# A change to a kernel

A Trainium2 kernel in raw Bass. Each change is traced through the code before it is run; then its result is given, and at the end why.

## The inputs

From the reference program:

~~~python
D_MODEL = 1024
BATCH = 1
SEQ = 1024
DEPTH = 2
GRID_W = 64
CTX_LEN = 256
ROPE_THETA = 10000.0
Q_BLOCK = 128
EPS = 1e-6
HALF_WIDTH = D_MODEL // 2
A_HEAD_DIM = 64
A_HEADS = HALF_WIDTH // A_HEAD_DIM
A_KV_HEADS = 2
A_WIDTH = A_HEADS * A_HEAD_DIM
A_KV_WIDTH = A_KV_HEADS * A_HEAD_DIM
B_HEAD_DIM = 128
B_HEADS = HALF_WIDTH // B_HEAD_DIM
B_WIDTH = B_HEADS * B_HEAD_DIM
B_CONV = 3
B_CHUNK = 128
IN_EVEN = A_WIDTH + 2 * A_KV_WIDTH + 4 * B_WIDTH + 4 * B_HEADS
MIX_EVEN = A_WIDTH + B_WIDTH
C_HEAD_DIM = 64
C_V_DIM = 2 * C_HEAD_DIM
C_HEADS = HALF_WIDTH // C_V_DIM
C_WIDTH = C_HEADS * C_V_DIM
D_HEADS = 4
D_Q_LORA = 256
D_KV_LORA = 128
D_NOPE = 64
D_ROPE = 32
D_V_DIM = HALF_WIDTH // D_HEADS
D_WIDTH = D_HEADS * D_V_DIM
IN_ODD = 3 * C_WIDTH + D_Q_LORA + D_KV_LORA + D_ROPE
MIX_ODD = C_WIDTH + D_WIDTH
N_EXPERTS = 32
N_GROUPS = 4
TOP_K = 2
D_EXPERT = 512
MOE_BLOCK = 128
kernel_name = "hybrid_gqa_mlstm_diffattn_mla_moe_prefix_dit"
~~~

The reference program's inputs, by name, type and shape:

~~~text
x: float32 [1, 1024, 1024]
c: float32 [1, 1024]
ctx: float32 [1, 256, 1024]
c_ctx: float32 [1024]
w_ada: float32 [2, 1024, 6144]
b_ada: float32 [2, 6144]
g_mix: float32 [2, 1024]
g_ffn: float32 [2, 1024]
e_w_in: float32 [1, 1024, 2832]
e_w_out: float32 [1, 1024, 1024]
e_g_q: float32 [1, 64]
e_g_k: float32 [1, 64]
e_conv_w: float32 [1, 3, 1024]
e_conv_b: float32 [1, 1024]
e_b_gates: float32 [1, 16]
e_g_h: float32 [1, 512]
o_w_in: float32 [1, 1024, 1952]
o_w_out: float32 [1, 1024, 1024]
o_g_qc: float32 [1, 64]
o_g_kc: float32 [1, 64]
o_lam: float32 [1, 4, 64]
o_g_sub: float32 [1, 128]
o_g_cq: float32 [1, 256]
o_w_uq: float32 [1, 256, 384]
o_g_ckv: float32 [1, 128]
o_w_ukv: float32 [1, 128, 768]
o_g_qd: float32 [1, 96]
o_g_kd: float32 [1, 96]
w_router: float32 [1024, 32]
b_router: float32 [32]
w1: float32 [2, 32, 1024, 512]
w3: float32 [2, 32, 1024, 512]
w2: float32 [2, 32, 512, 1024]
~~~

## The kernel

This version passes the check below. Parts that the changes do not touch are left out, as marked.

~~~python
import math
from contextlib import ExitStack
import numpy as np
import concourse.bass as bass
from concourse import mybir
F32 = mybir.dt.float32
I32 = mybir.dt.int32
U32 = mybir.dt.uint32
F32R = mybir.dt.float32r
ALU = mybir.AluOpType
ACT = mybir.ActivationFunctionType
AX = mybir.AxisListType
P = 128
D = 1024
KD = D // P
SEQ, CTX = 1024, 256
T = SEQ + CTX
NT, NTC = T // P, CTX // P
NTL = NT - NTC
# ... lines 20 to 22 left out
AH, AD, AKV = 8, 64, 2
# ... lines 24 to 26 left out
CH, CD, CV = 4, 64, 128
# ... lines 28 to 32 left out
NE, NG, DE = 32, 4, 512
PER = NE // NG
HALF = P // 2
UNIT = 32
MAXB = 2 * T // UNIT + 2 * NE - 3
AHEAD = 4
# ... lines 39 to 70 left out
    for _ in range(3):
# ... lines 72 to 81 left out
COL_C, COL_CC, COL_GMIX, COL_GFFN, COL_CW, COL_CB = 0, 8, 16, 32, 48, 72
COLS_B = 80
V_SH1, V_SC1, V_G1, V_SH2, V_SC2, V_G2 = range(6)
# ... lines 85 to 97 left out
        mm = pe.matmul(ps[:, (at + m) * 2:(at + m) * 2 + 2], row[:, m * P:(m + 1) * P], L.pick[:, :], start=True, stop=True)
    mm.then_inc(done, 1)
def ada_load(eng, A, q, dst, done):
    layer, col = q // (NCHUNK // 2), q % (NCHUNK // 2) * 512
# ... lines 102 to 111 left out
def modulation(nc, g, A, L):
    with nc.cleanup_on_exit():
# ... lines 114 to 126 left out
        turned, tanh_done, silu_done, picked = (nc.alloc_semaphore(n) for n in ("turned", "tanh_done", "silu_done", "picked"))
        x_sq = nc.alloc_semaphore("mod_x_sq")
        mod_mm, row_out, mod_turned = (nc.alloc_semaphore("mod_" + n) for n in ("mm", "row_out", "turned"))
# ... lines 130 to 132 left out
            def _(sp):
                sp.dma_start(rows_a[:, :], A["b_ada"].rearrange("l (a p) -> (l a) p", p=P)).then_inc(vec_in, 16)
                for at, name, pat in ((COL_C, "c", "a (k p) -> (a k) p"), (COL_CC, "c_ctx", "(k p) -> k p"),
                                      (COL_GMIX, "g_mix", "a (k p) -> (a k) p"), (COL_GFFN, "g_ffn", "a (k p) -> (a k) p"),
                                      (COL_CW, "e_conv_w", "a w (k p) -> (a w k) p"), (COL_CB, "e_conv_b", "a (k p) -> (a k) p")):
                    src = A[name].rearrange(pat, p=P)
                    sp.dma_start(rows_b[at:at + src.shape[0], :], src).then_inc(vec_in, 16)
                sp.dma_start(g.consts[:, :], A["consts"]).then_inc(const_in, 16)
                for b in range(EARLY):
                    ada_load(sp, A, b, wa[b], w_in[b])
                    if b == 1:
                        for h in range(2):
                            sp.dma_start(L.x[:, h, :], A["ctx"][0, h * P:(h + 1) * P, :]).then_inc(L.x_in[h], 16)
                for name, dst in g.broadcasts:
                    sp.dma_start(dst, A[name].partition_broadcast(P)).then_inc(L.rest_in, 16)
                sp.dma_start(g.rope[:, :, :], A["rope"].rearrange("(t p) r -> p t r", p=P)).then_inc(L.rest_in, 16)
                for at, (a, b), group in W_COLUMNS:
                    sp.dma_start(L.w[:, :, at:at + b - a], A["e_w_in"][0, :, a:b].rearrange("(k p) n -> p k n", p=P)).then_inc(L.w_in[group], 16)
            @block.tensor
            def _(pe):
                pe.wait_ge(const_in, 16)
                pe.wait_ge(vec_in, 16 * 7)
                pe.transpose(ps_cols[:, 0:COLS_A], rows_a[:, :], g.ident[0:COLS_A, 0:COLS_A])
                pe.transpose(ps_cols[:, 128:128 + COLS_B], rows_b[:, :], g.ident[0:COLS_B, 0:COLS_B]).then_inc(turned, 1)
                pe.wait_ge(silu_done, 1)
                pe.wait_ge(picked, 1)
                def turn(q):
                    pe.wait_ge(row_out, q + 1)
                    ada_turn(pe, L, ps_mt, 4 * q, mrow[:, q % 2, :], mod_turned)
                for q in range(EARLY):
                    pe.wait_ge(w_in[q], 16)
                    if q >= 2:
                        pe.wait_ge(row_out, q - 1)
                    ada_product(pe, L, ps_mod[:, q % 2, :], wa[q], mod_mm)
                    if q:
                        turn(q - 1)
                turn(EARLY - 1)
            @block.scalar
            def _(act):
                act.wait_ge(c.sem, 3)
                act.activation(th[:, :], g.cols[:, 0:2 * KD], ACT.Tanh, scale=0.5).then_inc(tanh_done, 1)
                for q in range(EARLY):
                    act.wait_ge(mod_mm, q + 1)
                    if q >= 2:
                        act.wait_ge(mod_turned, q - 1)
                    act.copy(mrow[:, q % 2, :], ps_mod[:, q % 2, :]).then_inc(row_out, 1)
                    if q == 1:
                        for h in range(2):
                            act.wait_ge(L.x_in[h], 16)
                            act.activation(ps_sq[:, h, :], L.x[:, h, :], ACT.Square, accum_out=L.xs[:, h, 0:1]).then_inc(x_sq, 1)
            @block.vector
            def _(dve):
                dve.memset(L.cs[:, :, :], 0.0).then_inc(*c.up())
                dve.wait_ge(turned, 1)
                dve.tensor_copy(L.ba[:, :], ps_cols[:, 0:COLS_A]).then_inc(*c.up())
                dve.tensor_copy(g.cols[:, :], ps_cols[:, 128:128 + COLS_B]).then_inc(*c.up())
                dve.tensor_tensor(L.pick[:, :], g.ident[:, 0:2], g.ident[:, 32:34], ALU.add).then_inc(*c.up())
                dve.wait_ge(*c.now())
                dve.tensor_tensor(L.pick[:, :], L.pick[:, :], g.ident[:, 64:66], ALU.add).then_inc(*c.up())
                dve.wait_ge(*c.now())
                dve.tensor_tensor(L.pick[:, :], L.pick[:, :], g.ident[:, 96:98], ALU.add).then_inc(picked, 1)
                dve.wait_ge(tanh_done, 1)
                dve.scalar_tensor_tensor(out=th[:, :], in0=th[:, :], scalar=1.0, in1=g.cols[:, 0:2 * KD], op0=ALU.add, op1=ALU.mult).then_inc(*c.up())
                dve.wait_ge(*c.now())
                dve.tensor_scalar(L.cs[:, :, 0:2], th[:, :].rearrange("p (a k) -> p k a", a=2), 0.5, None, ALU.mult).then_inc(silu_done, 1)
                for h in range(2):
                    dve.wait_ge(x_sq, h + 1)
                    dve.tensor_scalar(L.xs[:, h, 1:2], L.xs[:, h, 0:1], 1.0 / D, EPS, ALU.mult, ALU.add).then_inc(*c.up())
                    rstd(dve, c, L.xs[:, h, 2:3], L.xs[:, h, 1:2], L.xs[:, h, 3:4], L.xs[:, h, 4:5])
                    dve.wait_ge(*c.now())
                    dve.tensor_scalar(L.x[:, h, :], L.x[:, h, :], L.xs[:, h, 2:3], None, ALU.mult).then_inc(*c.up())
                dve.wait_ge(mod_turned, EARLY)
                dve.tensor_tensor(g.mod[:, 0:4 * EARLY, :], ps_mt[:, 0:8 * EARLY].rearrange("p (a w) -> p a w", w=2),
                                  L.ba[:, 0:4 * EARLY].unsqueeze(2).to_broadcast([P, 4 * EARLY, 2]), ALU.add).then_inc(*c.up())
                dve.wait_ge(*c.now())
                ada_gain(dve, g, 0, 0).then_inc(*c.up())
# ... lines 209 to 252 left out
def even_project(nc, g, A, L):
    QK = AW + AKW
    Z0, V0 = W_Z, W_V
    with nc.cleanup_on_exit():
# ... lines 257 to 274 left out
        def s(name):
            return nc.alloc_semaphore("ep_" + name)
# ... lines 277 to 285 left out
        with nc.Block() as block:
            @block.sync
            def _(sp):
                with sp.Fori(0, PAIRS - 1) as j:
                    for h in range(2):
                        sp.wait_ge(t_done, j * 4 + 2 * h + 2)
                        sp.dma_start(x[:, h, :], A["x"][0, bass.ds(j * 256 + h * P, P), :]).then_inc(x_in[h], 16)
            @block.gpsimd
            def _(pool):
                pool.memset(zeros[:, :], 0.0).then_inc(zeroed, 1)
                pool.wait_ge(zeroed, 1)
                pool.wait_ge(L.w_in[2], 16)
                rows = g.y_dram.rearrange("(b p) d -> p b d", p=P)
                for half in range(2):
                    pool.dma_start(rows[:, :, half * 512:(half + 1) * 512],
                                   zeros[:, :].unsqueeze(1).to_broadcast([P, YB, 512])).then_inc(filled, 16)
                pool.wait_ge(filled, 32)
            @block.tensor
            def _(pe):
# ... lines 305 to 314 left out
                def rows(i, h, groups):
# ... lines 316 to 474 left out
def even_mlstm(nc, g, A, L):
    NC = 64
    def s(name):
        return nc.alloc_semaphore("ml_" + name)
    with nc.cleanup_on_exit():
# ... lines 480 to 507 left out
        ps_c = nc.alloc_psum_tensor("ml_ps_c", [P, 2, 512], F32)
# ... lines 509 to 536 left out
        with nc.Block() as block:
            @block.sync
            def _(sp):
# ... lines 540 to 552 left out
                def body(it, step, tiles):
                    for par in range(2):
                        for d in range(2):
                            b = 2 * par + d
                            tok, row = tiles(par)[d] * P, step * 4 + 4 * par
# ... lines 558 to 670 left out
            def _(act):
# ... lines 672 to 682 left out
                def gate(cc):
# ... lines 684 to 732 left out
            def _(dve):
# ... lines 734 to 818 left out
                def weigh(u, d):
                    dve.wait_ge(s_done, u + 1)
                    dve.wait_ge(w_ready, u + 5)
                    dve.wait_ge(n_done, u + 1)
                    dve.tensor_tensor(sw[:, d, :, :], ps_s[:, 0, :].rearrange("p (h t) -> p h t", t=P), wt[:, d, :, :], ALU.mult).then_inc(sw_ready, 1)
# ... lines 824 to 855 left out
def even_attend(nc, g, A, L):
# ... lines 857 to 890 left out
    def s(name):
        return nc.alloc_semaphore("ea_" + name)
    with nc.cleanup_on_exit():
# ... lines 894 to 902 left out
        ps_o = nc.alloc_psum_tensor("ea_ps_o", [P, 512], F32)
# ... lines 904 to 913 left out
        with nc.Block() as block:
            @block.tensor
            def _(pe):
                def scores(n, ci):
# ... lines 918 to 922 left out
                    for kv in range(AKV):
                        rows = slice(AD * kv, AD * kv + AD)
# ... lines 925 to 946 left out
                def values(t, kt):
# ... lines 948 to 952 left out
                    for kv in range(AKV):
                        rows = slice(AD * kv, AD * kv + AD)
# ... lines 955 to 1072 left out
def broadcast_rows(pe, g, ps, col, done):
    for k in range(KD):
        mm = pe.matmul(ps[:, k * P:(k + 1) * P], col[:, k:k + 1].to_broadcast([P, P]), g.ident, start=True, stop=True)
    mm.then_inc(done, 1)
def mix_out(nc, g, A, layer, M, R):
    tag = f"mo{layer}_"
    HW = 512
    def s(name):
        return nc.alloc_semaphore(tag + name)
# ... lines 1082 to 1084 left out
    for _, kind in tiles:
        if kind not in kinds:
            kinds.append(kind)
    NROW = 3 * len(kinds)
    NH = 1 if M.turned else 2
    with nc.cleanup_on_exit():
        w = nc.alloc_sbuf_tensor(tag + "w", [P, KD, D], F32)
        wr = nc.alloc_sbuf_tensor(tag + "wr", [P, KD, NE], F32)
        rows = nc.alloc_sbuf_tensor(tag + "rows", [P, NROW, D], F32)
        x = M.room[:, 0:4 * D].rearrange("p (h d) -> p h d", h=4)
        cT = nc.alloc_sbuf_tensor(tag + "cT", [P, 2, KD, P], F32)
# ... lines 1096 to 1104 left out
        ps_c = nc.alloc_psum_tensor(tag + "ps_c", [P, 2, 512], F32)
        ps_o = nc.alloc_psum_tensor(tag + "ps_o", [P, D], F32)
# ... lines 1107 to 1113 left out
        r_in, row_mm, row_out = s("r_in"), s("row_mm"), s("row_out")
        x_in, x_st = [s(f"x_in{b}") for b in range(4)], [s(f"x_st{b}") for b in range(4)]
# ... lines 1116 to 1118 left out
        x_new, x_sq, f_ready, f_done, f_act = s("x_new"), s("x_sq"), s("f_ready"), s("f_done"), s("f_act")
# ... lines 1120 to 1122 left out
        ps_row = (ps_o[:, :], ps_c[:, :, :].rearrange("p a n -> p (a n)"))
        groups = [(0, 2)] + [(a, min(a + 4, N)) for a in range(2, N, 4)]
        with nc.Block() as block:
# ... lines 1126 to 1197 left out
            def _(pe):
# ... lines 1199 to 1218 left out
                def out(n):
                    if n:
                        pe.wait_ge(o_free, n)
                    for half in range(2):
                        for k in range(KD):
# ... lines 1224 to 1227 left out
                            row = M.turned(tiles[n][0], k) if M.turned and k < 4 else cT[:, n % 2, k, :]
# ... lines 1229 to 1277 left out
            def _(act):
# ... lines 1279 to 1296 left out
                def parts_of(n):
# ... lines 1298 to 1300 left out
                    act.copy(parts[:, :], ps_r[:, 0:P]).then_inc(parts_out, 1)
                def logits(n):
# ... lines 1303 to 1305 left out
                    act.activation(lg[:, n % 2, :], ps_l[:, 0:NE], ACT.Tanh, scale=0.5).then_inc(lg_ready, 1)
# ... lines 1307 to 1328 left out
            def _(dve):
# ... lines 1330 to 1332 left out
                for a, b in groups:
# ... lines 1334 to 1343 left out
                    dve.sem_inc(stats, 1)
# ... lines 1345 to 1347 left out
                for n, (tile, kind) in enumerate(tiles):
                    base, h = 3 * kinds.index(kind), n % 2
                    dve.wait_ge(o_done, n + 1)
                    if n == 0:
                        dve.wait_ge(row_out, NROW)
# ... lines 1353 to 1355 left out
                    dve.tensor_tensor(f[:, h, :], ps_o[:, :], rows[:, base, :], ALU.mult).then_inc(o_free, 1)
                    dve.wait_ge(o_free, n + 1)
                    dve.wait_ge(x_in[n % 4], 16 * (n // 4 + 1))
                    dve.tensor_tensor(x[:, n % 4, :], x[:, n % 4, :], f[:, h, :], ALU.add).then_inc(x_new, 1)
# ... lines 1360 to 1366 left out
                    dve.tensor_tensor(f[:, h, :], f[:, h, :], rows[:, base + 2, :], ALU.add).then_inc(f_ready, 1)
                    if n > 1:
                        scores(n - 2)
                if M.late:
                    dve.wait_ge(ada_turned, 1)
                    at = slice(4 * M.late[0], 4 * M.late[-1] + 4)
                    dve.tensor_tensor(g.mod[:, at, 0], ps_c[:, 0, 0:4 * len(M.late)], g.ba[:, at], ALU.add).then_inc(*c.up())
                    own()
                    scale, gain = 48 + V_SC2 * KD, COL_GFFN + KD
# ... lines 1376 to 1385 left out
    M.heads, M.rows = BH, L.hb[:, :, :]
    M.gain = g.bc["e_g_h"].rearrange("p (n d) -> p n d", d=BD)
    M.gate = L.qT[:, :, :].rearrange("p a t -> p (a t)").rearrange("p (n d) -> p n d", d=BW)
# ... lines 1389 to 1394 left out
def odd_front(nc, g, A, L, R):
# ... lines 1396 to 1401 left out
    def s(name):
        return nc.alloc_semaphore("of_" + name)
    with nc.cleanup_on_exit():
# ... lines 1405 to 1407 left out
        x, y, row = L.scratch[:, 0:D], L.scratch[:, D:3 * D].rearrange("p (k d) -> p k d", k=2), L.scratch[:, 3 * D:4 * D]
# ... lines 1409 to 1429 left out
        up_in, g_in, x_in, y_in, x_st, v_st = s("up_in"), s("g_in"), s("x_in"), s("y_in"), s("x_st"), s("v_st")
        row_mm, row_out, lam_sum, lam_exp = s("row_mm"), s("row_out"), s("lam_sum"), s("lam_exp")
        y_scaled, x_new, x_sq, xh_ready, t_done, h_ready = s("y_scaled"), s("x_new"), s("x_sq"), s("xh_ready"), s("t_done"), s("h_ready")
# ... lines 1433 to 1437 left out
        with nc.Block() as block:
            @block.sync
            def _(sp):
# ... lines 1441 to 1443 left out
                def load_x(n):
                    if n:
                        sp.wait_ge(xh_ready, n)
                    if lats(n):
                        sp.wait_ge(x_st, 16 * lats(n))
# ... lines 1449 to 1458 left out
                for n in range(NT + 1):
                    if 0 < n < NT:
                        load_x(n)
                    if n < NT and lat(n):
                        sp.wait_ge(x_new, n + 1)
                        sp.dma_start(g.x_dram[n * P:(n + 1) * P, :], x).then_inc(x_st, 16)
                    if n == 1:
                        sp.wait_ge(x_new, NTC)
# ... lines 1467 to 1471 left out
                sp.wait_ge(x_st, 16 * NTL)
                sp.wait_ge(v_st, 16 * NT)
            @block.gpsimd
            def _(pool):
                for n in range(NT):
                    if n:
                        pool.wait_ge(t_done, n)
                        pool.wait_ge(x_sq, n)
                    for k in range(2):
                        pool.indirect_dma_start(out=y[:, k, :], out_offset=None, in_=R.y_dram,
                                                in_offset=bass.IndirectOffsetOnAxis(R.dest[:, 2 * n + k:2 * n + k + 1].bitcast(U32), 0)).then_inc(y_in, 16)
                pool.wait_ge(y_in, 32 * NT)
            @block.tensor
            def _(pe):
                for n, (kind, ps) in enumerate(((1, ps_a), (0, ps_x))):
                    broadcast_rows(pe, g, ps[:, :, :].rearrange("p a n -> p (a n)"), g.mod[:, V_G2 * KD:V_G2 * KD + KD, kind], row_mm)
                def turn_x(n):
# ... lines 1489 to 1492 left out
                    else:
                        pe.wait_ge(row_out, 2)
# ... lines 1495 to 1499 left out
                def rows(n, m):
# ... lines 1501 to 1568 left out
            def _(act):
                act.wait_ge(row_mm, 1)
                act.copy(ctx_row, ps_a[:, :, :]).then_inc(row_out, 1)
                act.wait_ge(row_mm, 2)
                act.copy(row, ps_x[:, :, :].rearrange("p a n -> p (a n)")).then_inc(row_out, 1)
                def scale_y(n):
                    act.wait_ge(y_in, 32 * (n + 1))
                    act.activation(y[:, 0, :], y[:, 0, :], ACT.Copy, scale=R.gate[:, n, 0:1]).then_inc(y_scaled, 1)
                def squares(n):
                    act.wait_ge(x_new, n + 1)
                    act.activation(y[:, 1, :], x, ACT.Square, accum_out=xs[:, 0:1]).then_inc(x_sq, 1)
                def modulate(n):
# ... lines 1581 to 1584 left out
                    for k in range(KD):
                        m = act.activation(hT[:, n % 2, k, :], ps_a[:, k // 4, (k % 4) * P:(k % 4 + 1) * P], ACT.Identity,
                                           scale=g.gain[:, 1, 0, k:k + 1, kind], bias=g.mod[:, 48 + V_SH1 * KD + k:48 + V_SH1 * KD + k + 1, kind])
# ... lines 1588 to 1597 left out
                def k_out(n):
# ... lines 1599 to 1601 left out
                    act.copy(qk[:, CW:], ps_r[:, bank["k"], :]).then_inc(out["k"], 1)
                def q_out(n):
                    if lat(n):
                        act.wait_ge(done["q"], lats(n + 1))
                        act.copy(qk[:, 0:CW], ps_r[:, bank["q"], :]).then_inc(out["q"], 1)
# ... lines 1607 to 1612 left out
                def v_out(n):
# ... lines 1614 to 1616 left out
                    act.copy(vst[:, 0:CW], ps_r[:, bank["v"], :]).then_inc(out["v"], 1)
                def turned_qk(n):
# ... lines 1619 to 1621 left out
                    act.copy(L.kcT[:, :, n * P:(n + 1) * P], ps_a[:, 1, :].rearrange("p (a n) -> p a n", n=P)).then_inc(qt_out, 1)
                def turned_lat(n):
# ... lines 1624 to 1626 left out
                    act.copy(L.kdT[:, :, n * P:(n + 1) * P], ps_x[:, 1, :].rearrange("p (a n) -> p a n", n=P)).then_inc(lt_out, 1)
                def turned_z(n):
# ... lines 1629 to 1632 left out
                    act.copy(zT[:, a:, :], ps_a[:, 0, a * P:3 * P].rearrange("p (k t) -> p k t", t=P)).then_inc(zt_out, 1)
                def up_out(n):
# ... lines 1635 to 1641 left out
                    for half, ps in enumerate((ps_r[:, bank["k"], 0:KV], ps_x[:, 0, 0:KV])):
                        kv = ps.rearrange("p (n d) -> p n d", d=DN + DV)
                        act.copy(qk2[:, DH + 2 * half:DH + 2 * half + 2, 0:DN], kv[:, :, 0:DN])
                        act.copy(vst[:, CW + half * 2 * DV:CW + (half + 1) * 2 * DV].rearrange("p (n d) -> p n d", d=DV), kv[:, :, DN:])
                    act.copy(qk2[:, DH:, DN:DK], zl[:, LZ:].unsqueeze(1).to_broadcast([P, DH, DR])).then_inc(u_out, 1)
# ... lines 1647 to 1681 left out
            def _(dve):
# ... lines 1683 to 1685 left out
                def combine_tile(n):
                    dve.wait_ge(y_scaled, n + 1)
                    if n == 0:
                        dve.wait_ge(row_out, 2)
                    dve.scalar_tensor_tensor(out=y[:, 0, :], in0=y[:, 1, :], scalar=R.gate[:, n, 1:2], in1=y[:, 0, :], op0=ALU.mult, op1=ALU.add).then_inc(*c.up())
                    own()
                    if lat(n):
                        dve.tensor_tensor(y[:, 0, :], y[:, 0, :], row, ALU.mult).then_inc(*c.up())
# ... lines 1694 to 1698 left out
                    dve.tensor_tensor(x, x, y[:, 0, :], ALU.add).then_inc(x_new, 1)
# ... lines 1700 to 1739 left out
                def heads_out(n):
# ... lines 1741 to 1743 left out
                    part = slice(0 if lat(n) else NHQ, 2 * NHQ)
# ... lines 1745 to 1754 left out
                    dve.sem_inc(qkr_ready, 1)
                def latent_heads_out(n):
                    dve.wait_ge(sq2_done, n + 1)
                    part = slice(0 if lat(n) else DH, 2 * DH)
# ... lines 1759 to 1770 left out
                    dve.sem_inc(lr_ready, 1)
# ... lines 1772 to 1794 left out
def odd_attend(nc, g, A, L):
    units = [(t, kind, i) for t in range(NTL) for kind, i in
# ... lines 1797 to 1809 left out
    def s(name):
        return nc.alloc_semaphore("oa_" + name)
    with nc.cleanup_on_exit():
# ... lines 1813 to 1818 left out
        ps_o = nc.alloc_psum_tensor("oa_ps_o", [P, 2, 512], F32)
# ... lines 1820 to 1823 left out
        with nc.Block() as block:
            @block.sync
            def _(sp):
                rows = g.v_dram.rearrange("(t p) d -> p t d", p=P)
                sp.dma_start(L.vc[:, :, :], rows[:, 0:NT - 1, 0:CW]).then_inc(vc_in, 16)
                sp.dma_start(L.vc_last, g.v_dram[(NT - 1) * P:T, 0:CW]).then_inc(vc_in, 16)
                sp.dma_start(L.vd[:, :, :], rows[:, :, CW:]).then_inc(vd_in, 16)
            @block.tensor
            def _(pe):
                def scores(n, ci):
# ... lines 1834 to 1837 left out
                    for part in range(2):
                        if kind == "diff":
                            rows = slice(CD * part, CD * part + CD)
                            q, keys = L.qcT[rows, i, t * P:(t + 1) * P], L.kcT[rows, i, a:b]
# ... lines 1842 to 1844 left out
                def turn(J, gi):
# ... lines 1846 to 1854 left out
                    for at, kt in enumerate(GROUPS[gi]):
                        mm = pe.transpose(ps_t[:, group % 2, at * P:(at + 1) * P], sx[:, n % 3, m, kt * P:(kt + 1) * P], g.ident)
# ... lines 1857 to 1890 left out
            def _(act):
                def exp(n, part):
                    act.wait_ge(m_ready, 2 * n + part + 1)
                    act.activation(sx[:, n % 3, part, :], sx[:, n % 3, part, :], ACT.Exp, scale=-1.0,
                                   bias=mins[:, n % 3, part, 3:4], accum_out=sums[:, n % 3, part:part + 1]).then_inc(e_done, 1)
                def turn_out(J, gi):
                    act.wait_ge(t_done, NG_ * J + gi + 1)
                    if gi == 0 and J > 2:
                        act.wait_ge(o_done, J - 2)
                    kts = GROUPS[gi]
                    act.copy(pT[:, J % 3, kts[0] * P:(kts[-1] + 1) * P], ps_t[:, (NG_ * J + gi) % 2, 0:len(kts) * P]).then_inc(t_out, 1)
                exp(0, 0)
                exp(0, 1)
                for n in range(N):
                    turns = [(J, gi) for J in jobs_in(n) for gi in range(NG_)]
                    for at, (J, gi) in enumerate(turns):
                        if at < 2 and n + 1 < N:
                            exp(n + 1, at)
                        turn_out(J, gi)
# ... lines 1910 to 1963 left out
def odd_mix(g, A, L):
    M = Shared()
    M.sections = [(NTL // 2, 0, 0)]
# ... lines 1967 to 1969 left out
    M.heads, M.rows = CH, L.cat[:, :, 0:CW]
    M.gain = L.gain["o_g_sub"].unsqueeze(1).to_broadcast([P, CH, CV])
    M.gate = None
# ... lines 1973 to 1977 left out
def route(nc, g, A, layer, R, nt, early, block):
    tag = f"rt{layer}_"
    n, m = nt * NE, nt * NG
    QU = P // UNIT
    fixed = FIXED
    def s(name):
        return nc.alloc_semaphore(tag + name)
# ... lines 1985 to 1992 left out
    code, diag, choose = sb("code", NE), sb("diag", NE), sb("choose", NE)
# ... lines 1994 to 1998 left out
    tok, row_no, quarter = sb("tok", nt), sb("row_no", LISTW), sb("quarter", 1)
    low = R.work[:, 0:2 * nt * UNIT].rearrange("p (a b) -> p a b", b=UNIT)
    high = R.work[:, 2 * nt * UNIT:2 * nt * (UNIT + LISTW)]
    ps_a = R.ps_u[:, 0, :]
    ps_b = R.ps_u[:, 1, :]
    ps_c = R.ps_y[:, 0, :]
# ... lines 2005 to 2011 stand in the diff
        return ap[:, 0:n].rearrange("p (a e) -> p a e", e=PER)
    def te(ap):
        return ap[:, 0:n].rearrange("p (t e) -> p t e", e=NE)
    @block.gpsimd
    def _(pool):
        for ap, pattern, base_at, step in ((down[:, :], [[-1, PER]], PER, 0), (number[:, :], [[1, NE]], 0, 0),
                                           (tok[:, :], [[4 * P, nt]], QU, 4), (row_no[:, :], [[1, LISTW]], 0, 0)):
            pool.iota(ap, pattern=pattern, base=base_at, channel_multiplier=step, allow_small_or_imprecise_dtypes=True).then_inc(consts, 1)
    @block.sync
    def _(sp):
        for q in range(early, fixed * CHUNKS):
            load_chunk(sp, A, layer, R, q // CHUNKS, q // CHUNKS, q % CHUNKS)
        sp.wait_ge(R.tabled, 1)
        for u in range(fixed, RING // CHUNKS):
# ... lines 2026 to 2033 stand in the diff
        for t in range(1, nt):
            mm = pe.matmul(ps_a[:, t * NE:n], g.ones, tmp[:, 0:n - t * NE], start=False, stop=t == nt - 1)
        mm.then_inc(counted, 1)
        pe.wait_ge(ranked, 1)
        pe.matmul(ps_c[:, 0:NE], spread[0:NE, :], choose[0:NE, :], start=True, stop=True).then_inc(sorted_, 1)
        pe.wait_ge(based, 1)
        pe.matmul(ps_d[:, 0:NE], spread2[0:NE, :], g.ident[0:NE, 0:NE], start=True, stop=True).then_inc(base_in, 1)
        pe.wait_ge(low_in, 1)
        for a in range(2 * nt):
            pe.wait_ge(high_in, a + 1)
            for q in range(P // UNIT):
                mm = pe.matmul(ps_l[q * UNIT:(q + 1) * UNIT, 0:LISTW], low[:, a, :], high[:, a * LISTW:(a + 1) * LISTW], start=a == 0, stop=a == 2 * nt - 1)
        mm.then_inc(list_mm, 1)
    @block.vector
    def _(dve):
# ... lines 2049 to 2053 left out
        for q in range(P // UNIT):
            dve.memset(quarter[q * UNIT:(q + 1) * UNIT, :], float(q - QU)).then_inc(*c.up())
# ... lines 2056 to 2085 left out
        for part, last in ((slice(0, fixed), lead[:, :]), (slice(fixed, NE), number[:, fixed:NE]))[0 if fixed else 1:]:
# ... lines 2087 to 2089 left out
        dve.tensor_tensor(diag[0:NE, :], code[0:NE, :], g.ident[0:NE, 0:NE], ALU.mult).then_inc(*c.up())
        own()
        dve.tensor_reduce(E_, diag[0:NE, :], AX.X, ALU.add).then_inc(*c.up())
        own()
        dve.tensor_scalar(diag[0:NE, :], code[0:NE, :], E_, None, ALU.is_gt).then_inc(*c.up())
        dve.tensor_scalar(spread[0:NE, :], g.ones[0:NE, :], E_, None, ALU.mult).then_inc(*c.up())
        own()
        dve.tensor_reduce(rk, diag[0:NE, :], AX.X, ALU.add).then_inc(*c.up())
# ... lines 2098 to 2100 left out
        dve.sem_inc(ranked, 1)
# ... lines 2102 to 2104 left out
        dve.tensor_scalar(units_i[:, :], ps_c[:, 0:NE], float(NE * (UNIT - 1)), None, ALU.add).then_inc(*c.up())
# ... lines 2106 to 2116 left out
        dve.scalar_tensor_tensor(out=diag[0:NE, :], in0=first[0:NE, :], scalar=float(UNIT), in1=choose[0:NE, :], op0=ALU.mult, op1=ALU.mult).then_inc(*c.up())
        own()
        dve.tensor_reduce(E_, diag[0:NE, :], AX.X, ALU.add).then_inc(*c.up())
# ... lines 2120 to 2128 left out
        dve.sem_inc(R.tabled, 1)
# ... lines 2130 to 2139 left out
        dve.tensor_copy(R.dest[:, 0:2 * nt], place[:, :]).then_inc(*c.up())
        own()
        dve.tensor_scalar(lo[:, :], R.dest[:, 0:2 * nt], UNIT - 1, None, ALU.bitwise_and).then_inc(*c.up())
        dve.tensor_scalar(hi[:, :], R.dest[:, 0:2 * nt], 5, None, ALU.logical_shift_right).then_inc(*c.up())
# ... lines 2144 to 2147 left out
        dve.tensor_tensor(low, row_no[:, 0:UNIT].unsqueeze(1).to_broadcast([P, 2 * nt, UNIT]), lo_f[:, :].unsqueeze(2).to_broadcast([P, 2 * nt, UNIT]), ALU.is_equal).then_inc(low_in, 1)
# ... lines 2149 to 2160 left out
        for k in range(2):
            dve.tensor_tensor(R.gate[:, 0:nt, k], gs[:, k * nt:(k + 1) * nt], gs[:, 3 * nt:4 * nt], ALU.mult).then_inc(*c.up())
        dve.wait_ge(list_mm, 1)
        dve.tensor_scalar(R.list[:, :], ps_l[:, 0:LISTW], quarter[:, 0:1], None, ALU.add).then_inc(R.listed, 1)
def expert_of(sp, R, u):
    return sp.value_load(R.perm[0:1, bass.ds(u, 1)], min_val=0, max_val=NE - 1)
def load_chunk(sp, A, layer, R, e, u, c):
    slot = (u * CHUNKS + c) % RING
    name, part = (("w1", "w3")[c % 2], c // 2) if c < 4 else ("w2", c - 4)
    src = A[name][layer, bass.ds(e, 1), :, :].rearrange("o (p c k) n -> c p (o k n)", p=P, c=2)[part]
    sp.dma_start(R.slots[slot].rearrange("p h n -> p (h n)"), src).then_inc(R.w_in[slot], 16)
def experts(nc, g, A, layer, M, R, block):
    tag = f"ex{layer}_"
    def s(name):
        return nc.alloc_semaphore(tag + name)
    QU = P // UNIT
    idx = nc.alloc_sbuf_tensor(tag + "idx", [P, AHEAD], I32)
    xg = R.work[:, 0:AHEAD * 256]
    xs, xT = R.work[:, 1024:1280], R.work[:, 1280:1536]
    th, hr, hT = R.work[:, 1536:1664], R.work[:, 1664:1792], R.work[:, 1792:1920]
    y = R.work[:, 1920:2944]
    ps_h, ps_y = R.ps_g[:, 0:256], R.ps_y[:, 0, 0:256]
    w_used, written = s("w_used"), s("written")
    idx_done, idx_seen, xs_free, x_ready, x_turned = s("idx_done"), s("idx_seen"), s("xs_free"), s("x_ready"), s("x_turned")
    gathered = [s(f"gathered{at}") for at in range(AHEAD)]
# ... lines 2186 to 2192 stand in the diff
        return nc.s_assert_within(v, low, high, skip_runtime_bounds_check_because="MAXB rounds at most, two at least for an expert")
    def span_of(eng, u):
        entry = eng.value_load(R.table[0:1, u:u + 1], min_val=1, max_val=64 * 256 - 1)
        return inside(entry // 64, 0, MAXB - 2 * NE) + 2 * u, inside(entry % 64, 1, T // UNIT)
    @block.sync
    def _(sp):
        for u in range(3, NE):
            e = expert_of(sp, R, u)
            for c in range(CHUNKS):
                q = u * CHUNKS + c
                if q < RING:
                    load_chunk(sp, A, layer, R, e, u, c)
                    continue
                of, chunk = (q - RING) // CHUNKS, (q - RING) % CHUNKS
                if chunk == 0 or (of, chunk) == (0, 0):
                    start, more = span_of(sp, of)
                    last = start + more
                sp.wait_ge(w_used, last * CHUNKS + (3, 3, 5, 5, 12, 13)[chunk])
                load_chunk(sp, A, layer, R, e, u, c)
        if layer:
            start, more = span_of(sp, NE - 3)
            sp.wait_ge(w_used, (start + more) * CHUNKS + 3)
            for n in range(NTL):
                sp.dma_start(R.x_left(n), M.x_rows(n)).then_inc(R.x_in, 16)
    @block.gpsimd
    def _(pool):
        def gather(gb, at):
            pool.tensor_copy(idx[:, at:at + 1], R.list[:, bass.ds(gb, 1)]).then_inc(idx_done, 1)
            pool.wait_ge(idx_done, gb + 1)
            pool.sem_inc(idx_seen, 1)
            pool.indirect_dma_start(out=xg[:, at * 256:(at + 1) * 256], out_offset=None, in_=R.f_dram.rearrange("t (q d) -> (t q) d", q=QU),
                                    in_offset=bass.IndirectOffsetOnAxis(idx[:, at:at + 1].bitcast(U32), 0),
                                    bounds_check=T * QU - 1, oob_is_err=False).then_inc(gathered[at], 16)
        def take_rows(i, at):
            pool.wait_ge(gathered[at], i * 16 + 16)
            pool.wait_ge(x_turned, i * AHEAD + (at + 1))
            pool.sem_inc(xs_free, 1)
            pool.tensor_copy(xs, xg[:, at * 256:(at + 1) * 256]).then_inc(x_ready, 1)
            pool.wait_ge(x_ready, i * AHEAD + (at + 1))
        pool.sem_inc(x_turned, 1)
        pool.wait_ge(R.tabled, 1)
        fours = inside((total_rounds(pool) + AHEAD) // AHEAD, 2, MAXB // AHEAD + 1)
        pool.wait_ge(R.listed, 1)
# ... lines 2236 to 2240 left out
        gather(AHEAD, 0)
        for at in range(1, AHEAD):
            take_rows(0, at)
            gather(AHEAD + at, at)
        with pool.Fori(1, fours) as i:
            for at in range(AHEAD):
                take_rows(i, at)
                gather(nc.s_assert_within(i * AHEAD + (AHEAD + at), 2 * AHEAD, LISTW - 1, skip_runtime_bounds_check_because="rounds more than there are, which nothing reads"), at)
        for at in range(AHEAD):
            pool.wait_ge(gathered[at], fours * 16 + 16)
# ... lines 2251 to 2257 stand in the diff
        def up(u, gb):
            pe.wait_ge(x_turned, gb + 2)
            pe.wait_ge(h_ready, gb + 1)
            for c in range(0, 4, 2):
                take(u, c)
                take(u, c + 1)
                at = (u * CHUNKS + c) % RING
                w = R.pair(at).rearrange("p a h n -> p a (h n)")
                for kk in range(4):
                    for n in range(QU):
                        rows, k = slice(n * UNIT, (n + 1) * UNIT), 2 * c + kk
                        mm = pe.matmul(ps_h[rows, :], xT[:, k * UNIT:(k + 1) * UNIT], w[:, :, kk * DE + n * P:kk * DE + (n + 1) * P], start=k == 0, stop=k == KD - 1)
                        if kk % 2 == 0 and n == 0:
# ... lines 2271 to 2277 stand in the diff
                w = R.slots[(u * CHUNKS + 4 + i) % RING]
                for kk in range(2):
                    k = 2 * i + kk
                    for n in range(QU):
                        mm = pe.matmul(ps_y[n * UNIT:(n + 1) * UNIT, :], hT[:, k * UNIT:(k + 1) * UNIT], w[:, kk, n * 256:(n + 1) * 256], start=k == 0, stop=k == 3)
                        if kk == 0 and n == 0:
                            mm.then_inc(w_used, 1)
            mm.then_inc(y_done, 1)
        pe.wait_ge(R.tabled, 1)
        up(0, 0)
        pe.sem_inc(w_used, 2)
        for u in range(NE):
# ... lines 2290 to 2293 left out
            with pe.Fori(0, more) as b:
                gb = inside(start + b + 1, 1, MAXB - 1)
                up(u, gb)
                down(u, gb)
        total = total_rounds(pe)
        down(NE - 1, total)
        pe.wait_ge(y_done, total)
        for reached in (x_turned, up_done, y_done):
            pe.sem_inc(reached, AHEAD)
    @block.scalar
    def _(act):
        act.sem_inc(th_used, 1)
        for b in range(AHEAD):
            act.sem_inc(y_st[b], 16)
        def gate(gb):
            act.wait_ge(up_done, gb + 1)
# ... lines 2310 to 2324 stand in the diff
            store(now, now - 1, 0)
        with act.Fori(1, inside(total // AHEAD, 2, MAXB // AHEAD) + 1) as i:
            for j in range(AHEAD):
                now = i * AHEAD + j
                gate(now)
                store(now, (j - 1) % AHEAD, i if j else i + -1)
        for b in range(AHEAD):
            act.wait_ge(y_st[b], total // AHEAD * 16 + (32 if b < AHEAD - 1 else 16))
        act.sem_inc(written, 1)
    @block.vector
    def _(dve):
        dve.sem_inc(h_ready, 1)
        def hidden(gb):
            dve.wait_ge(th_done, gb + 1)
            dve.scalar_tensor_tensor(out=hr, in0=th, scalar=1.0, in1=ps_h[:, 0:P], op0=ALU.add, op1=ALU.mult).then_inc(th_used, 1)
            dve.wait_ge(th_used, gb + 2)
            dve.scalar_tensor_tensor(out=hr, in0=hr, scalar=0.5, in1=ps_h[:, P:2 * P], op0=ALU.mult, op1=ALU.mult).then_inc(h_ready, 1)
        def turn_x(gb):
            dve.wait_ge(x_ready, gb + 1)
            dve.transpose(xT.rearrange("p (k t) -> p k t", k=KD), xs.rearrange("p (r k) -> p k r", k=KD)).then_inc(x_turned, 1)
# ... lines 2345 to 2352 stand in the diff
        turn_h(0)
        with dve.Fori(1, total) as gb:
            dve.wait_ge(up_done, gb + 1)
            turn_x(gb + 1)
            dve.wait_ge(h_turned, gb)
# ... lines 2358 to 2376 stand in the diff
            sp.wait_ge(x_new, n + 1)
            sp.dma_start(R.final(n), x(n)).then_inc(x_st, 16)
        sp.wait_ge(x_st, 16 * NTL)
    @block.gpsimd
    def _(pool):
        total = pool.value_load(R.table[0:1, NE:NE + 1], min_val=2 * NE, max_val=MAXB)
        for b in range(AHEAD):
            stores = nc.s_assert_within((total + (AHEAD - 1 - b)) // AHEAD + 1, 2, MAXB // AHEAD + 2, skip_runtime_bounds_check_because="MAXB rounds at most, two at least for an expert")
            pool.wait_ge(R.y_st[b], stores * 16)
        pool.sem_inc(R.stored, 1)
# ... lines 2387 to 2435 stand in the diff
            R.list = nc.alloc_sbuf_tensor(f"list{layer}", [P, LISTW], I32)
            R.table = nc.alloc_sbuf_tensor(f"table{layer}", [P, NE + 1], I32)
            R.perm = nc.alloc_sbuf_tensor(f"perm{layer}", [P, NE], I32)
# ... lines 2439 to 2444 stand in the diff
            R.x_left = lambda n: R.slots[at + n // 2][:, n % 2, :]
            R.x_in = nc.alloc_semaphore(f"x_left_in{layer}")
            R.ps_u = nc.alloc_psum_tensor(f"ps_u{layer}", [P, 2, 512], F32)
            R.ps_y = nc.alloc_psum_tensor(f"ps_y{layer}", [P, 2, 512], F32)
            R.ps_l = nc.alloc_psum_tensor(f"ps_l{layer}", [P, 512], F32)
            R.ps_g = nc.alloc_psum_tensor(f"ps_g{layer}", [P, 512], F32)
            with nc.Block() as block:
# ... lines 2452 to 2455 left out
def build(nc, A, out, upto=99, only=None):
# ... lines 2457 to 2459 left out
    g.ident = g.consts[:, 0:P]
    g.ones = g.consts[:, P:2 * P]
    g.cols = nc.alloc_sbuf_tensor("cols", [P, COLS_B], F32)
    g.mod = nc.alloc_sbuf_tensor("mod", [P, 96, 2], F32)
    g.gain = nc.alloc_sbuf_tensor("gain", [P, 2, 2, KD, 2], F32)
# ... lines 2465 to 2472 left out
    R = Shared()
    R.f_dram = nc.dram_tensor("f_dram", (T, D), F32, kind="Internal").ap()
    g.y_dram = R.y_dram = nc.dram_tensor("y_dram", (P * YB, D), F32, kind="Internal").ap()
    R.dest = nc.alloc_sbuf_tensor("dest", [P, 2 * NT], I32)
    R.gate = nc.alloc_sbuf_tensor("gate", [P, NT, 2], F32)
    g.v_dram = nc.dram_tensor("v_dram", (T, CW + DH * DV), F32, kind="Internal").ap()
    R.scores = nc.alloc_sbuf_tensor("scores", [P, NT, NE], F32)
    with nc.cleanup_on_exit():
# ... lines 2481 to 2487 left out
        with nc.cleanup_on_exit():
# ... lines 2489 to 2491 left out
            L.x_in = [nc.alloc_semaphore(f"ep_x_in{h}") for h in range(2)]
# ... lines 2493 to 2512 left out
        R.w_in = [nc.alloc_semaphore(f"w_in{q}_0") for q in range(RING)]
        R.early, R.early_room = [], None
# ... lines 2515 to 2517 left out
    R.w_in = [nc.alloc_semaphore(f"w_in{q}_1") for q in range(RING)]
    early = nc.alloc_sbuf_tensor("w_early", [P, EARLY_SLOTS, 2, 1024], F32)
    R.early, R.early_room = [early[:, q, :, :] for q in range(EARLY_SLOTS)], early[:, :, :, :]
    R.slots = R.early
    with nc.cleanup_on_exit():
# ... lines 2523 to 2527 left out
        cat = nc.alloc_sbuf_tensor("cat1", [P, NTL * D], F32)
# ... lines 2529 to 2551 left out
    R.final = lambda t: out[0, t * P:(t + 1) * P, :]
    ffn(nc, g, A, 1, M, R, NTL, upto)
# ... lines 2554 to 2602 left out
~~~

## The check

Each version is built for the chip and then run in the instruction-level simulator with its race detector on. The run must end, and the outputs must be finite and agree with the reference within bounds. A version can fail by a data race, a semaphore race, a deadlock, NaN or inf, wrong values, a read of memory that it has not written, or a refusal by the build. The simulator fills memory that was never written with NaN and refuses most reads of bytes that still belong to an earlier tile.

## Change 1, to the kernel above

~~~diff
--- before.py
+++ after.py
@@ -2005,7 +2005,7 @@
     ps_d = R.ps_y[:, 1, :]
     ps_l = R.ps_l[:, :]
     c = Count(nc, tag + "dve_step")
-    R.tabled, R.listed = s("tabled"), s("listed")
+    R.tabled, R.listed, R.row_out, row_mm = s("tabled"), s("listed"), s("row_out"), s("row_mm")
     consts, assigned, counted, ranked, sorted_, based, base_in, low_in, high_in, list_mm = (
         s("consts"), s("assigned"), s("counted"), s("ranked"), s("sorted"), s("based"), s("base_in"), s("low_in"), s("high_in"), s("list_mm"))
     def ge(ap):
@@ -2026,8 +2026,20 @@
             e = expert_of(sp, R, u)
             for q in range(u * CHUNKS, (u + 1) * CHUNKS):
                 load_chunk(sp, A, layer, R, e, u, q - u * CHUNKS)
+    if layer:
+        ps_row = R.ps_u[:, :, :].rearrange("p a n -> p (a n)")
+        @block.scalar
+        def _(act):
+            act.wait_ge(row_mm, 1)
+            for q in range(P // UNIT):
+                rows = slice(q * UNIT, (q + 1) * UNIT)
+                w = act.copy(R.row[rows, :], ps_row[rows, q * 256:(q + 1) * 256])
+            w.then_inc(R.row_out, 1)
     @block.tensor
     def _(pe):
+        if layer:
+            broadcast_rows(pe, g, ps_row, g.mod[:, 48 + V_G2 * KD:48 + V_G2 * KD + KD, 0], row_mm)
+            pe.wait_ge(R.row_out, 1)
         pe.wait_ge(assigned, 1)
         pe.matmul(ps_b[:, 0:n], g.ones, tmp[:, 0:n], start=True, stop=True).then_inc(counted, 1)
         pe.matmul(ps_a[:, 0:n], g.consts[:, 2 * P:3 * P], tmp[:, 0:n], start=True, stop=False)
@@ -2186,7 +2198,9 @@
     up_done, th_done, th_used, h_ready, h_turned = s("up_done"), s("th_done"), s("th_used"), s("h_ready"), s("h_turned")
     y_done, y_out = s("y_done"), s("y_out")
     y_st = R.y_st = [s(f"y_st{b}") for b in range(AHEAD)]
-    R.stored = s("stored")
+    R.stored, y_scaled = s("stored"), s("y_scaled")
+    yw = nc.alloc_sbuf_tensor(tag + "yw", [P, 256], F32)[:, :] if layer else None
+    y_free = y_scaled if layer else y_out
     def total_rounds(eng):
         return eng.value_load(R.table[0:1, NE:NE + 1], min_val=2 * NE, max_val=MAXB)
     def inside(v, low, high):
@@ -2251,7 +2265,7 @@
         pool.sem_inc(idx_seen, 1)
     @block.tensor
     def _(pe):
-        pe.sem_inc(y_out, 1)
+        pe.sem_inc(y_free, 1)
         def take(u, c):
             q = u * CHUNKS + c
             pe.wait_ge(R.w_in[q % RING], (q // RING + 1) * 16)
@@ -2271,7 +2285,7 @@
                             mm.then_inc(w_used, 1)
             mm.then_inc(up_done, 1)
         def down(u, now):
-            pe.wait_ge(y_out, now)
+            pe.wait_ge(y_free, now)
             pe.wait_ge(h_turned, now)
             for i in range(2):
                 take(u, 4 + i)
@@ -2310,15 +2324,20 @@
             act.wait_ge(th_used, gb + 1)
             act.activation(th, ps_h[:, 0:P], ACT.Tanh, scale=0.5).then_inc(th_done, 1)
         def store(now, b, uses):
-            act.wait_ge(y_done, now)
+            if layer:
+                act.wait_ge(y_scaled, now + 1)
+            else:
+                act.wait_ge(y_done, now)
             act.wait_ge(y_st[b], uses * 16 + 16)
             for n in range(QU):
-                w = act.copy(y[b * UNIT:(b + 1) * UNIT, n * 256:(n + 1) * 256], ps_y[n * UNIT:(n + 1) * UNIT, :])
+                w = act.copy(y[b * UNIT:(b + 1) * UNIT, n * 256:(n + 1) * 256], (yw if layer else ps_y)[n * UNIT:(n + 1) * UNIT, :])
             w.then_inc(y_out, 1)
             act.wait_ge(y_out, now + 1)
             act.dma_start(R.y_dram[bass.ds(now * UNIT + -UNIT, UNIT), :], y[b * UNIT:(b + 1) * UNIT, :]).then_inc(y_st[b], 16)
         act.wait_ge(R.tabled, 1)
         total = total_rounds(act)
+        if layer:
+            act.sem_inc(y_out, 1)
         gate(0)
         for now in range(1, AHEAD):
             gate(now)
@@ -2345,8 +2364,13 @@
         def turn_h(gb):
             dve.wait_ge(h_ready, gb + 2)
             dve.transpose(hT.rearrange("p (k t) -> p k t", t=UNIT), hr.rearrange("p (r k) -> p k r", r=UNIT)).then_inc(h_turned, 1)
+        def weigh(now):
+            dve.wait_ge(y_out, now)
+            dve.tensor_tensor(yw, ps_y, R.row[:, :], ALU.mult).then_inc(y_scaled, 1)
         turn_x(0)
         total = total_rounds(dve)
+        if layer:
+            dve.wait_ge(R.row_out, 1)
         dve.wait_ge(up_done, 1)
         turn_x(1)
         hidden(0)
@@ -2358,19 +2382,20 @@
             hidden(gb)
             dve.wait_ge(y_done, gb)
             turn_h(gb)
+            if layer:
+                weigh(gb)
+        if layer:
+            dve.wait_ge(y_done, total)
+            weigh(total)
+            dve.sem_inc(y_scaled, AHEAD)
         dve.sem_inc(th_used, AHEAD)
 def combine(nc, g, A, M, R, block):
     def s(name):
         return nc.alloc_semaphore("cb_" + name)
     x = R.x_left
     y = [R.slots[n] for n in range(NTL)]
-    row = R.slots[NTL][:, 0, :]
-    diag = R.slots[NTL + 1].rearrange("p h (a n) -> p (h a) n", n=P)
-    ps_row = R.ps_u[:, :, :].rearrange("p a n -> p (a n)")
-    ps = (R.ps_y[:, :, :].rearrange("p a n -> p (a n)"), ps_row)
-    row_mm, row_out, gated, summed, y_scaled, y_added = (s(n) for n in ("row_mm", "row_out", "gated", "summed", "y_scaled", "y_added"))
-    x_used, x_new, x_st = s("x_used"), s("x_new"), s("x_st")
-    y_in = [s(f"y_in{n}") for n in range(NTL)]
+    x_half, x_new, x_st = s("x_half"), s("x_new"), s("x_st")
+    y_in = [[s(f"y_in{n}_{k}") for k in range(2)] for n in range(NTL)]
     @block.sync
     def _(sp):
         for n in range(NTL):
@@ -2387,49 +2412,19 @@
         for n in range(NTL):
             for k in range(2):
                 pool.indirect_dma_start(out=y[n][:, k, :], out_offset=None, in_=R.y_dram,
-                                        in_offset=bass.IndirectOffsetOnAxis(R.dest[:, 2 * n + k:2 * n + k + 1].bitcast(U32), 0)).then_inc(y_in[n], 16)
+                                        in_offset=bass.IndirectOffsetOnAxis(R.dest[:, 2 * n + k:2 * n + k + 1].bitcast(U32), 0)).then_inc(y_in[n][k], 16)
         for n in range(NTL):
-            pool.wait_ge(y_in[n], 32)
-    @block.tensor
-    def _(pe):
-        broadcast_rows(pe, g, ps_row, g.mod[:, 48 + V_G2 * KD:48 + V_G2 * KD + KD, 0], row_mm)
-        for n in range(1, NTL, 2):
-            pe.wait_ge(y_in[n], 32)
-            pe.wait_ge(gated, n // 2 + 1)
-            if n > 4:
-                pe.wait_ge(x_used, n - 3)
-            elif n > 1:
-                pe.wait_ge(row_out, 1)
-            for half in range(2):
-                for k in range(2):
-                    mm = pe.matmul(ps[n // 2 % 2][:, half * 512:(half + 1) * 512], diag[:, n - 1 + k, :], y[n][:, k, half * 512:(half + 1) * 512], start=k == 0, stop=k == 1)
-            mm.then_inc(summed, 1)
-    @block.scalar
-    def _(act):
-        act.wait_ge(row_mm, 1)
-        act.copy(row, ps_row).then_inc(row_out, 1)
-        for n in range(1, NTL, 2):
             for k in range(2):
-                w = act.activation(diag[:, n - 1 + k, :], g.ident, ACT.Copy, scale=R.gate[:, n, k:k + 1])
-            w.then_inc(gated, 1)
-        for n in range(0, NTL, 2):
-            act.wait_ge(y_in[n], 32)
-            act.activation(y[n][:, 0, :], y[n][:, 0, :], ACT.Copy, scale=R.gate[:, n, 0:1]).then_inc(y_scaled, 1)
+                pool.wait_ge(y_in[n][k], 16)
     @block.vector
     def _(dve):
-        dve.wait_ge(row_out, 1)
         dve.wait_ge(R.x_in, 16 * NTL)
         for n in range(NTL):
-            if n % 2 == 0:
-                dve.wait_ge(y_scaled, n // 2 + 1)
-                dve.scalar_tensor_tensor(out=y[n][:, 0, :], in0=y[n][:, 1, :], scalar=R.gate[:, n, 1:2], in1=y[n][:, 0, :], op0=ALU.mult, op1=ALU.add).then_inc(y_added, 1)
-                dve.wait_ge(y_added, n // 2 + 1)
-                dve.tensor_tensor(y[n][:, 0, :], y[n][:, 0, :], row, ALU.mult).then_inc(x_used, 1)
-            else:
-                dve.wait_ge(summed, n // 2 + 1)
-                dve.tensor_tensor(y[n][:, 0, :], ps[n // 2 % 2], row, ALU.mult).then_inc(x_used, 1)
-            dve.wait_ge(x_used, n + 1)
-            dve.tensor_tensor(x(n), x(n), y[n][:, 0, :], ALU.add).then_inc(x_new, 1)
+            dve.wait_ge(y_in[n][0], 16)
+            dve.scalar_tensor_tensor(out=x(n), in0=y[n][:, 0, :], scalar=R.gate[:, n, 0:1], in1=x(n), op0=ALU.mult, op1=ALU.add).then_inc(x_half, 1)
+            dve.wait_ge(x_half, n + 1)
+            dve.wait_ge(y_in[n][1], 16)
+            dve.scalar_tensor_tensor(out=x(n), in0=y[n][:, 1, :], scalar=R.gate[:, n, 1:2], in1=x(n), op0=ALU.mult, op1=ALU.add).then_inc(x_new, 1)
 def ffn(nc, g, A, layer, M, R, nt, upto):
     with nc.cleanup_on_exit():
         with nc.cleanup_on_exit():
@@ -2439,6 +2434,7 @@
             R.ring = nc.alloc_sbuf_tensor(f"w_ring{layer}", [P, RING - len(R.early), 2, 1024], F32)
             R.slots = R.early + [R.ring[:, q, :, :] for q in range(RING - len(R.early))]
             R.work = nc.alloc_sbuf_tensor(f"work{layer}", [P, WORK], F32)
+            R.row = nc.alloc_sbuf_tensor(f"row{layer}", [P, 256], F32)
             held = len(R.early)
             R.pair = lambda q: R.early_room[:, q:q + 2, :, :] if q < held else R.ring[:, q - held:q - held + 2, :, :]
             at = (NE * CHUNKS - RING) % RING
~~~

### Trace

1. The hunks in order.
- route names: adds semaphores `R.row_out` and `row_mm`.
- route, layer 1 only: a scalar block copies `ps_row` (both banks of `R.ps_u`) into `R.row` [P, 256]. The tensor block first runs `broadcast_rows` into `ps_row`, then waits `R.row_out` 1.
- experts names: adds `y_scaled`, `yw` [P, 256], `y_free`.
- Tensor: the initial `sem_inc` and the wait in `down` move to `y_free`.
- Scalar `store`: in layer 1 it waits `y_scaled` and reads `yw`; `act.sem_inc(y_out, 1)` is added.
- Vector: `weigh`, a wait on `R.row_out`, one `weigh` per loop trip and one at the end, then `sem_inc(y_scaled, AHEAD)`.
- combine: the tensor and scalar blocks go, `y_in` is split per k, and the vector block is two fused steps per tile.
- ffn: allocates `R.row`.

2. Layout of the row. In `down`, `ps_y[n*UNIT:(n+1)*UNIT, :]` receives hidden times `w[:, kk, n*256:(n+1)*256]`, so partition quadrant n holds output columns n*256 to n*256+255. The copy `R.row[rows, :]` from `ps_row[rows, q*256:(q+1)*256]` gives quadrant q columns q*256 and up. `broadcast_rows` makes the same row on all partitions: lhsT is `col[:, k:k+1]` broadcast to [P, P], rhs is ident, so out[m, j] = col[j]. The copies read bank 0 for q = 0, 1 and bank 1 for q = 2, 3. The layout agrees.

3. PSUM of the row. `ps_a` and `ps_b` are banks 0 and 1 of `R.ps_u`. The tensor queue waits `R.row_out` 1 before `pe.matmul(ps_b...)`. `w.then_inc(R.row_out, 1)` hangs only on the fourth copy. Does it cover the first three? The Trainium skill says the ScalarE queue is strict FIFO; the existing `store` puts its increment on the last of four copies in the same way, and `up_out` signals on its last copy too. Completion in order on one engine is what the increment needs, and FIFO execution supplies it; the four copies do not depend on each other. The DVE reads `ps_a`/`ps_b` only after `counted`, which follows.
The matmuls on the two banks: `mm.then_inc(done, 1)` sits on the last of eight, and the Trainium skill states that matmuls complete in program order. Each uses start=True on its own 128 columns with nothing accumulating, so clearing the bank's bits harms nothing.

4. Does a late `act` block collide with other users of `R.ps_u` before route? Its allocation is per layer, and the tensor engine reaches route after whatever preceded. `g.mod` at 48 + V_G2*8 = 88 to 95 was needed by the removed combine code under the same expression; `late` chunks write `g.mod` in `mix_out`, with `scale = 48 + V_SC2*KD` among them. That block ends before ffn's block. V_G2 is the last vector of layer 1; the chunk range of `M.late` is left out, but odd mix precedes ffn(1), and combine, inside ffn(1), had no later writer either. Written in time.

5. Is the scalar engine free for a route block? Several functions register on the same `block`; `route` already registers gpsimd, sync, tensor and vector, and experts adds `@block.scalar` later. Order within scalar: row copies, then experts. `act.wait_ge(R.tabled, 1)` comes after, and tensor needs `row_out` first: no cycle.

6. Space. `R.row` adds 1024 bytes per partition and `yw` 1024 bytes in layer 1; the total cannot be formed, and growth is small. `yw` is allocated inside experts as `idx` is. `R.row` is allocated for layer 0 too and unused there.

7. Tensor/vector counting in layer 1. `y_free = y_scaled`. `pe.sem_inc(y_scaled, 1)` makes 1. `down(u, now)` waits `y_scaled >= now`: for now = 1 that is the initial one. Round 1's matmuls finish and `y_done` is 1. `weigh(1)` waits `y_out >= 1`, met by `act.sem_inc(y_out, 1)`, writes `yw`, `y_scaled` = 2. `store(1)` waits `y_scaled >= 2`, copies, `y_out` = 2. `down(2)` waits `y_scaled >= 2`. `weigh(2)` waits `y_out >= 2`, so `yw` is free. `store(now)` has `act.wait_ge(y_out, now + 1)` ahead of its `dma_start`, which agrees.

8. Semaphore race question: `y_scaled` gets increments from two engines, PE's first and the DVE's. Can `store(1)`'s wait of 2, or another wait, be met without the PE increment? For DVE to do `weigh(1)` it has waited `y_done >= 1`, which PE posts after its `sem_inc`. The wait `down(1)` >= 1 follows PE's own increment, and DVE's first cannot precede `down(1)`. Ordered. The old code had the same form with `y_out` and act's increments.
For `y_out` in layer 1, the only incrementer is now act. Good.

9. Does the DVE have the right waits before `weigh`? In the loop: `dve.wait_ge(y_done, gb)`, `turn_h(gb)`, `weigh(gb)`. `ps_y` of round gb is finished. It is read before PE's `down(gb+1)`, which waits `y_scaled >= gb + 1`, posted by `weigh(gb)`. Safe for WAR and for bank collision. `ps_y = R.ps_y[:, 0, 0:256]`, one bank, used by tensor and now vector only in layer 1.
`ps_y` bank was `ps_c` in route, read by DVE earlier; DVE order and `h_turned` cover that as before.

10. Deadlock trace. DVE in trip gb: wait `up_done >= gb+1`, `turn_x(gb+1)`, wait `h_turned >= gb`, `hidden(gb)`, wait `y_done >= gb`, `turn_h(gb)`, `weigh(gb)` waiting `y_out >= gb`. PE order: up(0), then up(gb), down(gb). Trip 1: `up_done` 2 needs up(1), which waits `x_turned >= 3` and `h_ready >= 2`. `x_turned`: pool 1, turn_x(0), turn_x(1) gives 3. `hidden(0)` gives `h_ready` 2. down(1) waits `h_turned >= 1` from `turn_h(0)`. Fine. `weigh(1)` needs only the act `sem_inc`.
Trip 2: `weigh(2)` needs `y_out >= 2` from `store(1)`. ACT order: gate(0), gate(1), then store(1), and gate(2). gate(2) waits `up_done >= 3` and `th_used >= 3`. `store(1)` waits `y_scaled >= 2`, posted at DVE trip 1 after `hidden(1)`, which needs th_done 2 from gate(1), already done. No cycle: gate(now) precedes store(now); `hidden(now)` precedes `weigh(now)`. A middle trip: store(5) waits `weigh(5)`, and `weigh(5)` waits `y_out >= 5`, i.e. store(4). gate(6) after store(5) is needed by `hidden(6)` in the next trip. Fine.

11. The end. `with dve.Fori(1, total)` runs gb = 1 to total-1, as PE's last up is total-1 followed by `down(NE - 1, total)`. Then `wait_ge(y_done, total)`, `weigh(total)`, `y_scaled` = 1 + total, then +AHEAD. PE's `pe.wait_ge(y_done, total)` follows. Its `sem_inc(y_done, AHEAD)` may come before or after DVE's wait of total: it is after PE's own wait for real completion, so the DVE's wait implies the true rounds.
ACT runs surplus rounds: after rounds 1 to 3 the loop covers i = 1 to min(total//AHEAD), now up to total//4*4+3, at most total+3. `store(total+3)` needs `y_scaled >= total+4`; the supply is total+1+4 = total+5. Enough. The surplus stores copy stale but written `yw`, to rows of `R.y_dram` beyond the real ones, as before with `ps_y`.

12. Surplus race: can `store(total)` be met early by `sem_inc(y_scaled, AHEAD)`? `store(total)` waits total+1, and the increment of `weigh(total)` is an engine instruction while `dve.sem_inc` follows with no wait between. The Trainium skill's PSUM page warns that sequencer-only semaphore operations do not wait for earlier engine instructions to complete. So before `weigh(total)` completes, `y_scaled` is total, and the trailing +4 can make it total+4 while the multiply is still writing `yw`. ACT's `store(total)`, waiting `y_scaled >= total + 1`, would then pass and read `yw` in flight. Is there a wait that closes it? After `weigh(total)` the printed lines are `dve.sem_inc(y_scaled, AHEAD)` and `dve.sem_inc(th_used, AHEAD)`, with none.

13. Compare the other trailing increments: PE does `pe.wait_ge(y_done, total)` before its `sem_inc`s, precisely such a guard. For `th_used`, the last `hidden(total-1)` has `dve.wait_ge(th_used, gb + 2)` inside. In route, `dve.sem_inc(ranked, 1)` and `R.tabled` stand after left-out lines, which may hold `own()`. `act.sem_inc(written, 1)` follows waits on `y_st`. `pool.sem_inc(idx_seen, 1)` follows `idx_done`. So each visible trailing increment has a completion wait ahead of it, and the new one alone does not. A wait on a value reachable by two unordered increments is a semaphore race, and `yw` read during its write is the data race behind it.

14. The remaining places. combine: `x(n)` is updated in place under `R.x_in`; `y_in[n][k]` are waited at 16 each, single DMA per semaphore; `x_half` orders the second step, `x_new` the store. Value: x + g0*row*y0 + g1*row*y1, equal to before. The DVE `weigh` operands are one PSUM and one SBUF input, both starting at partition 0: legal. `y_in` adds eight semaphores while several vanish. `x_left` sits in slots from `at`, and `y` in slots 0 to NTL-1, unchanged. Rows are scaled by `R.row` before they go to y_dram only in layer 1, as wanted.

15. Weighing. Layout, counts, PSUM and combine all close. The fault left is `dve.sem_inc(y_scaled, AHEAD)` directly behind `weigh(total)`: `store(total)` can be met by either increment. The forecast is a semaphore race, which the detector would meet at that wait; a data race on `yw` is its second face.

Verdict before the run: it fails with a semaphore race (chance of passing: 14 in 100).

### Result

The version failed with a semaphore race.

~~~text
SemaphoreRace: Activation (I-32370) waits for semaphore $159 ex1_y_scaled >= 90, which can be met by DVE (I-31470) (incremented it to 90) and also by DVE (I-31471) (incremented it to 94): on hardware the wait may pass after either.
~~~

## Trying a fix

Step 12 found this fault. The message's 90 is `total + 1`, hence `total` is 89: I-31470 is the multiply of `weigh(total)`, I-31471 the `dve.sem_inc(y_scaled, AHEAD)`, and the Activation wait is `store(total)`. Between the two increments a DVE wait for `total + 1` is needed.

~~~diff
--- before.py
+++ after.py
@@ -2388,4 +2388,5 @@
             dve.wait_ge(y_done, total)
             weigh(total)
+            dve.wait_ge(y_scaled, total + 1)
             dve.sem_inc(y_scaled, AHEAD)
         dve.sem_inc(th_used, AHEAD)
~~~

The added wait counts one initial PE increment and `total` multiplies, so it can be met before `AHEAD` is added; the surplus increment then follows the increment that `store(total)` counted. Supply still reaches `total + 5`, against at most `total + 4` wanted. No cycle arises, since `weigh(total)` waits only on earlier rounds. No memory or semaphore is added. The main risk is a second fault in combine or the surplus stores that the first one hid. Chance of passing: 88 in 100.

The patched version passed the check.

The run confirms that the semaphore race is gone and that no second fault appears in the simulator; the patched version was not run on a chip. The patch cures the fault. It only orders the `AHEAD` increments of `y_scaled` and `th_used` after the multiply of `weigh(total)` has landed. No part of the change is undone.

## Why change 1 failed

An increment that a wait does not count, but that could meet the wait in place of one that it counts, is safe only if it is ordered after that wait or after the increments that the wait counts; queue order behind an unfinished multiply gives this `sem_inc` neither. Before the change, `store` waited on `y_done`, and `pe.wait_ge(y_done, total)` stood ahead of that semaphore's surplus increment. On a chip, `store(total)` could copy a partly written `yw` into real rows of `R.y_dram`.

The trace in hindsight. Step 12 decided the case and holds. Step 13 claimed too much in saying that the new increment alone lacks a completion wait: `pe.sem_inc(w_used, 2)` stands directly after `up(0, 0)`, whose matmuls post `w_used`, with no such wait ahead of it, and the patched version keeps it. With the run's total of 89, the last surplus store is 22*4 + 3 = 91 and waits for 92, within the supply of 94, as step 11 allows. The `yw` data race that step 13 named has the same cause and is closed by the same wait. The pass also settles, for the simulator, the doubts over row layout, PSUM reuse, space and combine. Step 3 inferred in-order completion of the four scalar copies from FIFO, and its claim about `counted` rested on left-out lines. Step 4's range of `M.late` and step 9's account of `ps_c` rested on left-out lines too.

To carry over. For each increment that some wait on the semaphore does not count, but that could meet the wait in place of one that it counts, check that it is ordered after that wait or after the increments that the wait counts. A place later in the same queue is not enough for a `sem_inc`, since the sequencer's increment can overtake an instruction that has not completed; a wait for that instruction's own increment, as here, supplies the order.
